# A change to a kernel

A Trainium2 kernel in raw Bass. Each change is traced through the code before it is run; then its result is given, and at the end why.

## The inputs

From the reference program:

~~~python
D_MODEL = 1024
BATCH = 1
SEQ = 256
DEPTH = 1
MEM_LEN = 256
RMS_EPS = 1e-6
SB_HEADS = 16
SB_HEAD_DIM = 64
SB_WIDTH = SB_HEADS * SB_HEAD_DIM
SB_BLOCK = 128
SSM_EXPAND = 2
SSM_INNER = SSM_EXPAND * D_MODEL
SSM_HEAD_DIM = 64
SSM_HEADS = SSM_INNER // SSM_HEAD_DIM
SSM_GROUPS = 4
SSM_STATE = 128
SSM_CONV = 4
SSM_CHUNK = 128
SSM_CONV_DIM = SSM_INNER + 2 * SSM_GROUPS * SSM_STATE
XA_HEADS = 4
XA_HEAD_DIM = D_MODEL // XA_HEADS
FFN_HIDDEN = ((8 * D_MODEL + 767) // 768) * 256
IN_SIZES = (SB_WIDTH, SB_WIDTH, SB_WIDTH, SSM_INNER, SSM_CONV_DIM, SSM_HEADS, D_MODEL, D_MODEL)
IN_WIDTH = 3 * SB_WIDTH + SSM_INNER + SSM_CONV_DIM + SSM_HEADS + 2 * D_MODEL
DEPTH_2 = 2
N_MIXERS = 3
HEAD_DIM = 64
N_MIX_HEADS = 12
MIX_WIDTH = N_MIX_HEADS * HEAD_DIM
N_MEM_HEADS = 4
MEM_WIDTH = N_MEM_HEADS * HEAD_DIM
OUT_WIDTH = MIX_WIDTH + MEM_WIDTH
Q_BLOCK = 128
MLA_Q_RANK = 256
MLA_KV_RANK = 128
MLA_NOPE_DIM = 64
MLA_ROPE_DIM = 32
MLA_V_DIM = 64
ROPE_THETA = 10000.0
def setup_inputs(seed=0):
    out = dict(first_inputs(seed))
    for name, value in second_inputs(seed + 1).items():
        if name != "x":
            out[name + "_2"] = value
    return out
def setup_inputs(seed=0):
    import zlib
    import numpy as np
    out = dict(_drawn_inputs(seed))
    spreads = {}
    factors = {'conv_b': 5.692,
     'g_ssm_norm': 3.977,
     'g_post_mix': 3.158,
     'g_pre_xa': 4.147,
     'g_mem': 2.731,
     'g_post_xa': 3.94,
     'g_pre_ffn': 3.745,
     'g_post_ffn': 5.345,
     'norm_mix_2': 3.481,
     'mem_norm_2': 8.0,
     'mem_q_gain_2': 8.0,
     'mem_k_gain_2': 8.0,
     'fox_q_gain_2': 8.0,
     'fox_k_gain_2': 8.0,
     'mla_qa_norm_2': 8.0,
     'mla_kva_norm_2': 5.242,
     'mla_q_gain_2': 8.0,
     'mla_k_gain_2': 8.0,
     'ffn_conv_b_2': 8.0}
    for name, (base, spread) in spreads.items():
        noise = np.random.default_rng([zlib.crc32(name.encode()), seed]).standard_normal(out[name].shape)
        drawn = base * np.exp(spread * noise) if base else spread * noise
        out[name] = jnp.asarray(drawn.astype(out[name].dtype))
    for name, factor in factors.items():
        out[name] = (out[name] * factor).astype(out[name].dtype)
    return out
~~~

## The kernel

This version passes the check below. Parts that the changes do not touch are left out, as marked.

~~~python
from contextlib import ExitStack
import math
import concourse.bass as bass
from concourse import mybir
F32 = mybir.dt.float32
F32R = mybir.dt.float32r
I32 = mybir.dt.int32
ALU = mybir.AluOpType
ACT = mybir.ActivationFunctionType
AX = mybir.AxisListType.X
P = 128
SEQ = 256
MT = SEQ // P
D = 1024
KD = D // P
# ... lines 16 to 21 left out
SSM_INNER, SSM_HEADS, SSM_HD, SSM_GROUPS, SSM_STATE = 2048, 32, 64, 4, 128
# ... lines 23 to 36 left out
MEM_W = MEM_HEADS * HD
# ... lines 38 to 66 left out
    def __init__(self, nc, ctx, name, known, unit=1):
        self.sem = ctx.enter_context(nc.semaphore(name))
        self.name, self.unit, self.n, self.counts = name, unit, 0, {}
        self.known = known.get(name)
    def at(self, *key):
        assert key not in self.counts, (self.name, key)
        self.n += 1
        self.counts[key] = self.n * self.unit
        return self.sem, self.unit
    def by(self, *key):
        return self.sem, self.unit if self.known is None else self.known[key]
class Kernel:
# ... lines 79 to 90 left out
        self.X_both = self.sb("x", [P, 2, KD, SEQ], F32R)
        self.X = [self.X_both[:, part, :, :] for part in range(2)]
# ... lines 93 to 97 left out
        self.ident, self.ones, self.upto, self.beyond, self.neg_from, self.neg_ones, self.strict, self.causal = (
            self.sb(name, [P, P]) for name in ("ident", "ones", "upto", "beyond", "neg_from", "neg_ones", "strict", "causal"))
# ... lines 100 to 107 left out
        self.bcast = self.sb("bcast", [P, 4, 32])
# ... lines 109 to 114 left out
        self.psum_a, self.psum_b, self.psum_c = (
            self.ctx.enter_context(nc.psum_tensor(n, [P, w], F32)) for n, w in (("psum_a", 1024), ("psum_b", 1024), ("psum_c", 2048)))
        self.stage = self.put("stage", [P, 5, P], y_hi_at)
        half = 4 * KD * SEQ
        self.stick_l = self.put("stick_l", [P, 2, 2, 384], y_hi_at + half)
        self.stick_w = self.put("stick_w", [P, 2, 2, 384], y_lo_at + half)
        self.rows = self.put("rows", [P, 2, 4, 4, P], y_lo_at)
# ... lines 122 to 127 left out
        at = self.top
# ... lines 129 to 138 left out
        self.late = self.put("late", [P, 2, GW], self.memory_kv_at)
# ... lines 140 to 157 left out
        self.both = self.put("ffn_both", [P, 2, 2, SEQ], at + 23040)
# ... lines 159 to 202 left out
    def weights(self):
# ... lines 204 to 212 left out
        def halves(unit, mat, col, n=512, k0=0, first=0):
            for h in range(2):
                block((unit, first + h), mat, k0 + 4 * h, 4, col, n)
        def square(unit, mat, col=0):
# ... lines 217 to 237 left out
        halves("dt", win, C_DT, SSM_HEADS)
# ... lines 239 to 244 left out
        for c in range(2):
            for h in range(2):
                halves(f"ssm{c}", ins["w_br_ssm"][0], 512 * c, k0=KD * h, first=2 * h)
# ... lines 248 to 280 left out
        self.bank = {name: (self.psum_a, self.psum_b)[j % 2] for j, (name, _) in enumerate(UNITS)}
        self.bank["z2"] = self.bank["xo0"] = self.bank["kv2"] = self.psum_a
        self.bank["xo1"] = self.bank["kv2_values"] = self.psum_b
        self.bank["ga0"] = self.bank["ga1"] = self.psum_c[:, 1024:2048]
        self.bank["mla0"], self.bank["mla1"] = self.psum_a, self.psum_b
        self.before = {name: UNITS[j - 2] for j, (name, _) in enumerate(UNITS) if j >= 2}
        del self.before["fmq"], self.before["fvf"]
        self.col_of, at = {}, 0
# ... lines 289 to 293 left out
    def semaphores(self, known):
        def new(name, unit=1):
            s = Signal(self.nc, self.ctx, name, known, unit)
            self.signals.append(s)
            return s
        self.arrived = [new(f"arrived{s}", 16) for s in range(SLOTS)]
        self.x_in = {(m, c): new(f"x_in{m}{c}", 16) for m, c in PARTS}
        self.first_rows, self.rows_in, self.consts_in = (new(n, 16) for n in ("first_rows", "rows_in", "consts_in"))
        self.gain_in, self.mem_in, self.stored = (new(n, 16) for n in ("gain_in", "mem_in", "stored"))
        self.rounded, self.split, self.used = new("rounded"), new("split"), new("used")
        self.rounded_first, self.split_first = new("rounded_first"), new("split_first")
        self.masks, self.cols_turned, self.cols_in, self.scaled_gains = (new(n) for n in ("masks", "cols_turned", "cols_in", "scaled_gains"))
        self.out_act, self.out_dve = new("out_act"), new("out_dve")
        (self.norm_sq_act, self.norm_sq_dve, self.norm_mean, self.norm_root, self.scaled_act, self.scaled_dve, self.turned, self.hi_made,
         self.lo_made) = (new(n) for n in ("norm_sq_act", "norm_sq_dve", "norm_mean", "norm_root", "norm_scaled_act", "norm_scaled_dve", "turned",
                                           "hi_made", "lo_made"))
        self.part_made, self.norm_part, self.post_part = new("part_made"), new("norm_part"), new("post_part")
        self.res_added, self.post_sq_act, self.post_gain_dve, self.post_sums, self.post_mean, self.post_root = (
            new(n) for n in ("res_added", "post_sq_act", "post_gain_dve", "post_sums", "post_mean", "post_root"))
        (self.stick_z, self.stick_min, self.stick_exp, self.stick_ln, self.stick_max, self.stick_logs, self.stick_s, self.stick_wt,
         self.stick_wm, self.stick_o, self.stick_hi, self.stick_lo) = (new("stick_" + n) for n in (
             "z", "min", "exp", "ln", "max", "logs", "s", "wt", "wm", "o", "hi", "lo"))
        self.dt_act, self.dt_dve, self.conv_act, self.conv_dve, self.conv_silu, self.xs_turned, self.xs_act, self.xs_dve = (
            new(n) for n in ("dt_act", "dt_dve", "conv_act", "conv_dve", "conv_silu", "xs_turned", "xs_act", "xs_dve"))
        self.cum_made, self.cum_exp = new("cum_made"), new("cum_exp")
        (self.ssd_rows, self.ssd_cb, self.ssd_bt, self.ssd_bn, self.ssd_xc, self.ssd_xd, self.ssd_cbm, self.ssd_state, self.ssd_state_in,
         self.ssd_off, self.ssd_skip, self.ssd_late, self.ssd_kept, self.ssd_seg, self.ssd_exp, self.ssd_decay, self.ssd_own,
         self.ssd_y) = (new("ssd_" + n) for n in (
             "rows", "cb", "bt", "bn", "xc", "xd", "cbm", "state", "state_in", "off", "skip", "late", "kept", "seg", "exp", "decay",
             "own", "y"))
        self.z_tanh, self.z_read, self.z_gated, self.z_sq, self.z_mean, self.z_root, self.z_norm, self.z_turned, self.z_hi, self.z_lo = (
            new("z_" + n) for n in ("tanh", "read", "gated", "sq", "mean", "root", "norm", "turned", "hi", "lo"))
        self.gate_made = new("gate_made")
        self.merge_made, self.merge_hi, self.merge_lo = (new("merge_" + n) for n in ("made", "hi", "lo"))
        self.rot_step, self.rot_made = new("rot_step"), new("rot_made")
        self.qk_in_v, self.rope_step_pool = new("sm_qk_in_v"), new("hd_rope_pool")
        (self.qk_turned, self.qk_in, self.scored, self.masked, self.peaked, self.peak_in, self.exped, self.inverse, self.normed,
         self.p_turned, self.p_in, self.weighed, self.o_hi, self.o_lo) = (new("sm_" + n) for n in (
             "qk_turned", "qk_in", "scored", "masked", "peaked", "peak_in", "exped", "inverse", "normed", "p_turned", "p_in", "weighed",
             "o_hi", "o_lo"))
        (self.ffn_clear, self.ffn_zero, self.ffn_both, self.ffn_pre, self.ffn_tap, self.ffn_silu, self.ffn_h, self.ffn_hi,
         self.ffn_lo) = (
            new("ffn_" + n) for n in ("clear", "zeroed", "both", "pre", "tap", "silu", "h", "hi", "lo"))
        (self.head_copy_act, self.head_copy_dve, self.head_sq, self.head_sum, self.head_mean, self.head_root, self.fox_gate, self.fox_gate_act,
         self.fox_cum, self.fox_cum_hi, self.fox_cum_lo, self.rope_step, self.rows_scaled, self.p_in_v, self.k_mem_turned, self.k_mem_in,
         self.fox_consts) = (new("hd_" + n) for n in (
             "copy_act", "copy_dve", "sq", "sum", "mean", "root", "gate", "gate_act", "cum", "cum_hi", "cum_lo", "rope", "scaled", "p_in_v",
             "k_mem_turned", "k_mem_in", "fox_consts"))
        self.lat_sq, self.lat_mean, self.lat_root, self.k_r_in, self.q_rope_in, self.k_rope_in, self.up_made, self.up_act, self.up_dve, self.extra_in = (
            new(n) for n in ("lat_sq", "lat_mean", "lat_root", "k_r_in", "q_rope_in", "k_rope_in", "up_made", "up_act", "up_dve", "extra_in"))
# ... lines 344 to 359 left out
def sync_program(k):
# ... lines 361 to 363 left out
    for p, (key, parts) in enumerate(k.pieces):
        s = p % SLOTS
        if p >= SLOTS:
            sp.wait_ge(*k.split.by(*k.pieces[p - SLOTS][0]))
# ... lines 368 to 380 left out
def dve_split(k, n=2):
    dve = k.nc.vector
    for p in range(k.dve_split_at, min(k.dve_split_at + n, len(k.pieces))):
# ... lines 384 to 386 left out
        dve.tensor_tensor(k.w_lo[:, s, 0:size], k.raw[:, s, 0:size], k.w_hi[:, s, 0:size].bitcast(F32),
                          ALU.subtract).then_inc(*k.split.at(*key))
    k.dve_split_at += n
def dve_split_part(k, j, of):
# ... lines 391 to 393 left out
    at = slice(n * j // of, n * (j + 1) // of)
# ... lines 395 to 397 left out
    if j == of - 1:
        t.then_inc(*k.split.at(*key))
# ... lines 400 to 406 left out
    key, last, s, at = half_of(k, k.act_split_at, h)
# ... lines 408 to 411 left out
def dve_split_half(k, h):
    dve = k.nc.vector
    key, _, s, at = half_of(k, k.dve_split_at, h)
    dve.wait_ge(*(k.rounded if h else k.rounded_first).by(*key))
    dve.tensor_tensor(k.w_lo[:, s, at], k.raw[:, s, at], k.w_hi[:, s, at].bitcast(F32), ALU.subtract).then_inc(
        *(k.split if h else k.split_first).at(*key))
    k.dve_split_at += h
def three(k, out_ap, l, r, start, stop):
    pe = k.nc.tensor
    pe.matmul(out_ap, l[0], r[0], start=start, stop=False, skip_group_check=True)
    pe.matmul(out_ap, l[0], r[1], start=False, stop=False, skip_group_check=True)
    return pe.matmul(out_ap, l[1], r[0], start=False, stop=stop, skip_group_check=True)
def piece_of(k, key, nk, n):
    s = k.place[key] % SLOTS
    return [w[:, s, 0:nk * n].rearrange("p (k n) -> p k n", n=n) for w in (k.w_hi, k.w_lo)]
def pe_bank(k, unit):
    pe = k.nc.tensor
    before, engines = k.before.get(unit, ("", ""))
    if "a" in engines:
        pe.wait_ge(*k.out_act.by(before))
    if "v" in engines:
        pe.wait_ge(*k.out_dve.by(before))
def pe_turned(k, unit, act_in, pieces=(0, 1), k0=0, first=True, last=True, after=None, in_halves=False):
    pe, ps = k.nc.tensor, k.bank[unit]
    for half, j in enumerate(pieces):
        pe.wait_ge(*(k.split_first if in_halves else k.split).by(unit, j))
        w = piece_of(k, (unit, j), 4, 512)
        for kt in range(4):
            kk = half * 4 + kt
            if in_halves and kt == 2:
                pe.wait_ge(*k.split.by(unit, j))
            if after:
                pe.wait_ge(*k.lo_made.by(after, kk))
            for c in range(4):
                mm = three(k, ps[:, c * SEQ:(c + 1) * SEQ], [x[:, kt, c * P:(c + 1) * P] for x in w],
                           [x[:, k0 + kk, :] for x in act_in], first and kk == 0 and c % 2 == 0, last and kk == 7)
            if in_halves and kk < 2:
                pe_turn_late(k, after, kk)
        mm.then_inc(*k.used.at(unit, j))
def pe_natural_half(k, ps, key, act_in, n, half, after=None):
    pe = k.nc.tensor
    pe.wait_ge(*k.split.by(*key))
    w = piece_of(k, key, 4, n)
    for kt in range(4):
        kk = half * 4 + kt
# ... lines 457 to 462 left out
def pe_natural(k, unit, act_in, n=512, after=None):
    for half in range(2):
        pe_natural_half(k, k.bank[unit], (unit, half), act_in, n, half, after)
def act_copy_out(k, unit, dst, scale=1.0):
    act, ps = k.nc.scalar, k.bank[unit]
    act.wait_ge(*k.used.by(unit, 1))
    act.activation(dst, tiles_of(ps[:, 0:512], dst.shape[1]), ACT.Copy, scale=scale).then_inc(*k.out_act.at(unit))
def dve_copy_out(k, unit, dst, scale=1.0):
    dve, ps = k.nc.vector, k.bank[unit]
    dve.wait_ge(*k.used.by(unit, 1))
    dve.tensor_scalar(dst, tiles_of(ps[:, 512:1024], dst.shape[1]), scale, None, ALU.mult).then_inc(*k.out_dve.at(unit))
def act_norm(k, tag, src, which=0):
    at = 8 + 4 * which
    k.nc.scalar.activation(k.junk_rows[:, 0, :], src[:, 0, :], ACT.Square, accum_out=k.squares[:, at:at + 1]).then_inc(*k.norm_sq_act.at(tag))
def dve_norm_sums(k, tag, src, which=0):
    dve, at = k.nc.vector, 8 + 4 * which
# ... lines 479 to 484 left out
def pool_norm(k, tag, which=0):
    pool, at = k.nc.gpsimd, 8 + 4 * which
    pool.wait_ge(*k.norm_mean.by(tag))
    pool.tensor_tensor(k.squares[:, at + 2:at + 4], k.squares[:, at:at + 2], k.half_neg[:, 0:2], ALU.pow).then_inc(*k.norm_root.at(tag))
def dve_norm_scale(k, tag, src, which=0):
    dve, at = k.nc.vector, 8 + 4 * which
    dve.wait_ge(*k.norm_root.by(tag))
    dve.tensor_scalar(k.normed_rows[:, 1, :], src[:, 1, :], k.squares[:, at + 3:at + 4], None, ALU.mult).then_inc(*k.scaled_dve.at(tag))
def act_norm_scale(k, tag, src, which=0):
    act, at = k.nc.scalar, 8 + 4 * which
# ... lines 495 to 503 left out
        ps = quarter(k, j)
# ... lines 505 to 509 left out
def pe_turn_by(k, tag, src, diagonal, kd):
    pe = k.nc.tensor
    for j in range(kd):
        ps = quarter(k, j)
        for m in range(MT):
            mm = pe.matmul(ps[:, m * P:(m + 1) * P], src[:, m, j * P:(j + 1) * P], diagonal[:, m, :], start=m == 0, stop=True,
                           skip_group_check=True)
# ... lines 517 to 564 left out
def pe_turn_parts(k, tag, whole=True):
# ... lines 566 to 570 left out
    for j in range(4):
        pe.transpose(quarter(k, j)[:, P:2 * P], k.normed_rows[:, 1, j * P:(j + 1) * P], k.ident[:]).then_inc(*k.turned.at(tag, j))
    for kk in range(2 if whole else 0):
# ... lines 574 to 588 left out
def dve_post_parts(k, tag, og, gain):
    dve, x = k.nc.vector, k.parts
    def rows(m, c):
# ... lines 592 to 627 left out
def dve_cross_post(k, halves):
    dve, x = k.nc.vector, k.parts
    def rows(m, c):
# ... lines 631 to 659 left out
def dve_add_parts(k, key, last):
    dve = k.nc.vector
    for m, c in PARTS:
        dve.wait_ge(*(k.part_made.by(*key, m, c) if (m, c) != (1, 1) else k.used.by(*last)))
        r = k.res[:, m, part(c)]
        dve.tensor_tensor(r, k.psum_c[:, D * m + 512 * c:D * m + 512 * c + 512], r, ALU.add).then_inc(*k.res_added.at(*key, m, c))
# ... lines 666 to 670 left out
    act.activation(ps[1], ps[1], ACT.Square, accum_out=sums[1]).then_inc(*k.out_act.at(unit))
# ... lines 672 to 678 left out
    for unit in units:
# ... lines 680 to 693 left out
def gpsimd_constants(k):
# ... lines 695 to 722 left out
        for at in range(0, P, ROPE):
            pool.dma_start(k.head_cols[at:at + ROPE, c:c + 1],
                           ins[name][0, HD:QK].rearrange("(d a) -> d a", a=1)).then_inc(*k.consts_in.at(name, "rope", at))
    for j, name in enumerate(("dt_bias", "a_log", "d_skip", "fox_b_f_2")):
        n = ins[name].shape[1]
        pool.dma_start(k.bcast[:, j, 0:n], ins[name][0].partition_broadcast(P)).then_inc(*k.consts_in.at(name))
# ... lines 729 to 747 left out
        mm = pe.transpose(ps[:, j * P:j * P + n], k.stage[0:n, j, :], k.ident[0:n, 0:n])
    mm.then_inc(*k.cols_turned.at(tag))
def dve_columns(k, tag, parts, ps):
    dve = k.nc.vector
    first, last = parts[0][0] * P, parts[-1][0] * P + parts[-1][1]
    dve.wait_ge(*k.cols_turned.by(tag))
    dve.tensor_copy(k.cols[:, first:last], ps[:, first:last]).then_inc(*k.cols_in.at(tag))
# ... lines 755 to 767 left out
        mm = pe.matmul(z[:, b, SEQ:384], k.k_t[r, j, P:SEQ], k.q_t[r, j, P:SEQ], start=False, stop=False, skip_group_check=True)
# ... lines 769 to 776 left out
        mm = pe.matmul(z[:, b, SEQ:384], k.neg_from[:], L[:, SEQ:384], start=False, stop=True, skip_group_check=True)
# ... lines 778 to 804 left out
def dve_stick_softplus(k, j):
    dve, z, L = k.nc.vector, stick_z(k, j), k.stick_l[:, j % 2, :, :]
    strict = k.strict[:].unsqueeze(1).unsqueeze(1).to_broadcast([P, 2, 2, P])
# ... lines 808 to 813 left out
def dve_stick_weights(k, j):
    dve = k.nc.vector
    strict = k.strict[:].unsqueeze(1).to_broadcast([P, 2, P])
# ... lines 817 to 824 left out
def pe_stick(k):
    k.nc.tensor.wait_ge(*k.cols_in.by("rest"))
    for unit in ("q0", "q1", "k0", "k1", "v0", "v1"):
# ... lines 828 to 847 left out
    pe_turned(k, "att0", k.Y, pieces=(0,), last=False)
# ... lines 849 to 851 left out
def pe_turned_tail(k):
    pe, ps = k.nc.tensor, k.bank["att0"]
    pe.wait_ge(*k.split.by("att0", 1))
    w = piece_of(k, ("att0", 1), 4, 512)
    for kt in range(4):
# ... lines 857 to 894 left out
def pe_gate_tiles(k):
    pe = k.nc.tensor
    for unit in ("ga0", "ga1"):
        if unit == "ga1":
            pe.wait_ge(*k.out_act.by("ga0"))
        for half in range(2):
            pe.wait_ge(*k.split.by(unit, half))
            w = piece_of(k, (unit, half), 4, 512)
            for kt in range(4):
                kk = half * 4 + kt
                for c in range(4):
                    mm = three(k, k.bank[unit][:, c * SEQ:(c + 1) * SEQ], [x[:, kt, c * P:(c + 1) * P] for x in w],
                               [x[:, kk, :] for x in k.X], kk == 0 and c % 2 == 0, kk == 7)
# ... lines 908 to 911 left out
    act, ps = k.nc.scalar, k.bank[f"ga{c}"]
# ... lines 913 to 919 left out
        m = k.merged[:, 4 * c:4 * c + 4, :]
        act.activation(m, m, ACT.Sigmoid).then_inc(*k.gate_made.at(c))
def act_gate(k, unit, dst, c):
    act, ps = k.nc.scalar, k.bank[unit]
    act.wait_ge(*k.used.by(unit, 1))
    act.activation(dst[:, 4 * c:4 * c + 2, :], tiles_of(ps[:, 0:512], 2), ACT.Sigmoid)
    act.activation(dst[:, 4 * c + 2:4 * c + 4, :], tiles_of(ps[:, 512:1024], 2), ACT.Sigmoid).then_inc(*k.out_act.at(unit))
def dve_att(k, c):
    unit = f"att{c}"
    dve, ps = k.nc.vector, k.bank[unit]
    dve.wait_ge(*k.used.by(unit, 1))
    dve.wait_ge(*k.gate_made.by(c))
    for j in range(2):
        m = k.merged[:, 4 * c + 2 * j:4 * c + 2 * j + 2, :]
        t = dve.tensor_tensor(m, tiles_of(ps[:, 512 * j:512 * j + 512], 2), m, ALU.mult)
    t.then_inc(*k.out_dve.at(unit))
def act_dt(k):
    act = k.nc.scalar
    tmp, a = k.dts[:, 2, :, :], k.bcast[:, 1, :]
    act.preload_act_table_set("natural_log_exp_and_others")
    act.activation(a, a, ACT.Exp).then_inc(*k.dt_act.at("a"))
    act.wait_ge(*k.dt_dve.by("min"))
    act.activation(tmp, tmp, ACT.Exp).then_inc(*k.dt_act.at("exp"))
    act.wait_ge(*k.dt_act.by("exp"))
    act.activation(tmp, tmp, ACT.Ln, bias=1.0).then_inc(*k.dt_act.at("ln"))
def dve_dt(k):
    dve, ps = k.nc.vector, k.bank["dt"]
    dt, adt, tmp = (k.dts[:, j, :, :] for j in range(3))
    dve.wait_ge(*k.used.by("dt", 1))
    for m in range(MT):
        t = dve.tensor_tensor(dt[:, m, :], ps[:, 512 * m:512 * m + SSM_HEADS], k.bcast[:, 0, :], ALU.add)
    t.then_inc(*k.out_dve.at("dt"))
    dve.wait_ge(*k.out_dve.by("dt"))
    dve.tensor_scalar(tmp, dt, 30.0, None, ALU.min).then_inc(*k.dt_dve.at("min"))
    dve.wait_ge(*k.dt_act.by("ln"))
    dve.tensor_tensor(dt, dt, tmp, ALU.max).then_inc(*k.dt_dve.at("dt"))
    dve.wait_ge(*k.dt_dve.by("dt"))
    for m in range(MT):
        dve.scalar_tensor_tensor(out=adt[:, m, :], in0=dt[:, m, :], scalar=-1.0, in1=k.bcast[:, 1, :], op0=ALU.mult,
                                 op1=ALU.mult).then_inc(*k.dt_dve.at("adt", m))
def conv_col(k, name, tap, j):
    at = k.col_of[name] + tap * (XBC // P) + j
    return k.cols[:, at:at + 1]
def act_conv_first(k, unit, u, tile):
    act, ps = k.nc.scalar, k.bank[unit]
    act.wait_ge(*k.used.by(unit, 1))
    for j in range(4):
# ... lines 967 to 972 left out
    for half in range(2):
# ... lines 974 to 976 left out
    dve, ps = k.nc.vector, k.bank[unit]
    for half in range(2):
# ... lines 979 to 989 left out
def pe_turn_back(k, c):
# ... lines 991 to 995 left out
    for j in range(4):
        for m in range(MT):
            at = 1024 * u + 512 * m + j * P
            mm = pe.transpose(k.psum_c[:, at:at + P], k.conv[:, u, j, m * P:(m + 1) * P], k.ident[:])
    mm.then_inc(*k.xs_turned.at(c))
def act_turn_back(k, c):
    act, u = k.nc.scalar, c % 2
    act.wait_ge(*k.xs_turned.by(c))
    act.activation(k.y_n[:, 0, c * GW:(c + 1) * GW], k.psum_c[:, 1024 * u:1024 * u + 512], ACT.Copy).then_inc(*k.xs_act.at(c))
def dve_turn_back(k, c):
    dve, u = k.nc.vector, c % 2
    dve.wait_ge(*k.xs_turned.by(c))
    dve.tensor_copy(k.y_n[:, 1, c * GW:(c + 1) * GW], k.psum_c[:, 1024 * u + 512:1024 * u + 1024]).then_inc(*k.xs_dve.at(c))
def pe_cum(k):
    pe, adt = k.nc.tensor, k.dts[:, 1, :, :]
    pe.wait_ge(*k.dt_dve.by("adt", 1))
    for c in range(MT):
        pe.matmul(k.psum_c[:, 32 * c:32 * c + 32], k.upto[:], adt[:, c, :], start=c == 0, stop=True, skip_group_check=True)
    pe.matmul(k.psum_c[:, 64:96], k.beyond[:], adt[:, 0, :], start=False, stop=True, skip_group_check=True).then_inc(*k.cum_made.at())
def act_cum(k):
    act = k.nc.scalar
    act.wait_ge(*k.cum_made.by())
    act.activation(k.dts[:, 3, :, :], k.psum_c[:, 0:64].rearrange("p (c h) -> p c h", c=MT), ACT.Copy)
    act.activation(k.dts[:, 4, 0, :], k.psum_c[:, 64:96], ACT.Copy).then_inc(*k.cum_exp.at("copied"))
# ... lines 1020 to 1028 left out
def ssd_products(k):
    pe = k.nc.tensor
    for g in range(SSM_GROUPS):
        unit = f"z{g}"
        ps = k.bank[unit]
        if g < 2:
            pe_bank(k, unit)
        for half in range(2):
            pe.wait_ge(*k.split.by(unit, half))
            w = piece_of(k, (unit, half), 4, 512)
            for kt in range(4):
                kk = 4 * half + kt
                for m in range(MT):
                    if g >= 2 and kk == 0:
                        pe.wait_ge(*k.z_read.by(g - 1, m))
                    mm = three(k, ps[:, m * 512:m * 512 + 512], [x[:, kk, m * P:(m + 1) * P] for x in k.X], [x[:, kt, :] for x in w],
# ... lines 1045 to 1048 left out
    for c in range(2):
        unit = f"gs{c}"
# ... lines 1051 to 1056 left out
        for half in range(2):
            pe.wait_ge(*k.split.by(unit, half))
            w = piece_of(k, (unit, half), 4, 512)
            for kt in range(4):
                kk = 4 * half + kt
                for j in range(4):
                    mm = three(k, k.bank[unit][:, j * SEQ:(j + 1) * SEQ], [x[:, kt, j * P:(j + 1) * P] for x in w],
                               [x[:, kk, :] for x in k.X], kk == 0 and j % 2 == 0, kk == 7)
# ... lines 1065 to 1067 left out
def pe_ssd_scores(k, g):
# ... lines 1069 to 1076 left out
    for c in range(MT):
        mm = pe.matmul(cb[:, P * c:P * c + P], k.b_t[:, g, P * c:P * c + P], k.c_t[:, g, P * c:P * c + P], start=c == 0, stop=True,
                       skip_group_check=True)
    mm.then_inc(*k.ssd_cb.at(g))
    pe.transpose(k.psum_b[:, 0:P], k.b_t[:, g, 0:P], k.ident[:]).then_inc(*k.ssd_bt.at(g))
# ... lines 1082 to 1119 left out
def dve_ssd_scores(k, g):
    dve, u = k.nc.vector, g % 2
    dve.wait_ge(*k.ssd_cb.by(g))
    dve.tensor_tensor(k.cb[:, u, :, :], k.psum_b[:, ssd_cb()].rearrange("p (c t) -> p c t", c=MT),
                      k.upto[:].unsqueeze(1).to_broadcast([P, MT, P]), ALU.mult).then_inc(*k.ssd_cbm.at(g))
# ... lines 1125 to 1128 left out
def dve_ssd_late(k, g):
# ... lines 1130 to 1133 left out
    dve.tensor_tensor(k.late[:, u, :].rearrange("p (h d) -> p h d", d=SSM_HD),
                      k.psum_b[:, 512:512 + GW].rearrange("p (h d) -> p h d", d=SSM_HD),
                      eac[:, 1, g * GH:g * GH + GH].unsqueeze(2).to_broadcast([P, GH, SSM_HD]), ALU.mult).then_inc(*k.ssd_late.at(g))
# ... lines 1137 to 1139 left out
    dve.tensor_tensor(x_1, x_1, k.late[:, u, :], ALU.add).then_inc(*k.ssd_kept.at(g))
# ... lines 1141 to 1165 left out
def dve_ssd_decay(k, n):
# ... lines 1167 to 1170 left out
    dve.tensor_tensor(r, r, k.cb[:, g % 2, c, :].unsqueeze(1).to_broadcast([P, 4, P]), ALU.mult).then_inc(*k.ssd_decay.at(g, c, q))
# ... lines 1172 to 1178 left out
        at = 512 * c + (4 * q + h) * SSM_HD
        mm = pe.matmul(k.psum_c[:, at:at + SSM_HD], k.rows[:, g % 2, 2 * c + q, h, :], k.xc[:, g % 2, c, 4 * q + h, :],
                       start=q == 0 and h == 0, stop=True, skip_group_check=True)
    mm.then_inc(*k.ssd_own.at(g, c, q))
def dve_ssd_own(k, n):
    (g, c, q), dve = ssd_steps()[n], k.nc.vector
    if q:
# ... lines 1186 to 1188 left out
        dve.tensor_tensor(x_c, k.psum_c[:, 512 * c:512 * c + 512], x_c, ALU.add).then_inc(*k.ssd_y.at(g, c))
# ... lines 1190 to 1299 left out
def gpsimd_ssd(k):
    k.nc.gpsimd.wait_ge(*k.used.by("att1", 1))
    k.nc.gpsimd.wait_ge(*k.dt_dve.by("adt", 1))
# ... lines 1303 to 1310 left out
    unit, act, u = f"z{g}", k.nc.scalar, g % 2
# ... lines 1312 to 1317 left out
    unit, dve, u = f"z{g}", k.nc.vector, g % 2
# ... lines 1319 to 1362 left out
    at = k.col_of["g_ssm_norm"] + g * 4 + j
    return [y[:, g * 4 + j, :] for y in k.Y], k.psum_c[:, 1024 * (g % 2) + j * SEQ:1024 * (g % 2) + (j + 1) * SEQ], k.cols[:, at:at + 1]
def act_z_turn(k, g):
    act = k.nc.scalar
    act.wait_ge(*k.z_turned.by(g))
    for j in range(4):
        (hi, _), src, gain = z_part(k, g, j)
        act.activation(hi, src, ACT.Copy, scale=gain).then_inc(*k.z_hi.at(g, j))
def dve_z_turn(k, g):
    dve = k.nc.vector
    for bank in range(2):
# ... lines 1374 to 1378 left out
def pe_ssm(k, c):
    pe, unit = k.nc.tensor, f"ssm{c}"
    pe_bank(k, unit)
    for g in range(SSM_GROUPS):
        pe.wait_ge(*k.split.by(unit, g))
# ... lines 1384 to 1386 left out
        for kt in range(4):
# ... lines 1388 to 1391 left out
def dve_ssm_merge(k, c):
    unit, dve = f"ssm{c}", k.nc.vector
    dve.wait_ge(*k.used.by(unit, 3))
    dve.wait_ge(*k.out_act.by(f"gs{c}"))
    for j in range(2):
# ... lines 1397 to 1403 left out
        dve.tensor_tensor(k.X[1][:, tiles, :], g, k.X[0][:, tiles, :].bitcast(F32), ALU.subtract).then_inc(*k.merge_lo.at(c, j))
def act_ssm_merge(k, c):
    act = k.nc.scalar
    for j in range(2):
        tiles = slice(4 * c + 2 * j, 4 * c + 2 * j + 2)
        act.wait_ge(*k.merge_made.by(c, j, "sum"))
        act.activation(k.X[0][:, tiles, :], k.gate_s[:, tiles, :], ACT.Copy).then_inc(*k.merge_hi.at(c, j))
def dve_rotary(k):
    dve = k.nc.vector
    ang, kk, red, posf = (k.rot[:, j, :, :] for j in range(4))
# ... lines 1414 to 1446 left out
def dve_peaks(k, i, b, peak, causal):
    dve, sc = k.nc.vector, score_of(k, b)
    dve.wait_ge(*k.scored.by(i, b))
    if causal:
        d = sc[:, 0:384].rearrange("p (b t) -> p b t", t=P)[:, 0:3:2, :]
        dve.tensor_tensor(d, d, k.causal[:].unsqueeze(1).to_broadcast([P, 2, P]), ALU.add).then_inc(*k.masked.at(i, b))
        dve.wait_ge(*k.masked.by(i, b))
    for m, (lo, hi) in enumerate(row_parts(causal)):
# ... lines 1455 to 1461 left out
    for m, (lo, hi) in enumerate(row_parts(causal)):
        act.activation(prob[:, b, lo:hi], sc[:, lo:hi], ACT.Exp, bias=peak[:, b, m:m + 1],
                       accum_out=total[:, b, m:m + 1]).then_inc(*k.exped.at(i, b, m))
def dve_normalize(k, i, b, prob, total, causal):
# ... lines 1466 to 1469 left out
    for m, (lo, hi) in enumerate(row_parts(causal)):
        dve.tensor_scalar(prob[:, b, lo:hi], prob[:, b, lo:hi], total[:, b, m:m + 1], None, ALU.mult).then_inc(*k.normed.at(i, b, m))
def pe_turn_prob(k, i, b, prob, causal):
    pe, ps = k.nc.tensor, k.psum_c[:, 512 * b:512 * b + 512]
    pe.wait_ge(*k.normed.by(i, b, 1))
    for j, at in enumerate([0, P, SEQ] if causal else [0, SEQ, P, SEQ + P]):
        mm = pe.transpose(ps[:, j * P:(j + 1) * P], prob[:, b, at:at + P], k.ident[:])
    mm.then_inc(*k.p_turned.at(i, b))
def act_turn_prob(k, i, b, prob_t, causal):
    act, n = k.nc.scalar, 384 if causal else 512
    act.wait_ge(*k.p_turned.by(i, b))
    act.activation(prob_t[:, b, 0:n], k.psum_c[:, 512 * b:512 * b + n], ACT.Copy).then_inc(*k.p_in.at(i, b))
def pe_weigh(k, b, at, values, prob_t, causal):
    pe = k.nc.tensor
    o = k.psum_c[:, 1024 + 512 * b + at:1024 + 512 * b + at + SEQ]
    pe.matmul(o, values[0], prob_t[:, b, 0:SEQ], start=at == 0, stop=False, skip_group_check=True)
    if causal:
        return pe.matmul(o[:, P:SEQ], values[1], prob_t[:, b, SEQ:384], start=False, stop=True, skip_group_check=True)
    return pe.matmul(o, values[1], prob_t[:, b, SEQ:512], start=False, stop=True, skip_group_check=True)
def turned_tiles(k, unit, act_in, half):
    pe, ps = k.nc.tensor, k.bank[unit]
    pe.wait_ge(*k.split.by(unit, half))
    w = piece_of(k, (unit, half), 4, 512)
    for kt in range(4):
        kk = 4 * half + kt
        for c in range(4):
            mm = three(k, ps[:, c * SEQ:(c + 1) * SEQ], [x[:, kt, c * P:(c + 1) * P] for x in w], [x[:, kk, :] for x in act_in],
                       kk == 0 and c % 2 == 0, kk == 7)
        if kt == 3:
            mm.then_inc(*k.used.at(unit, half))
        yield
def pe_cross_scores(k, i):
    pe = k.nc.tensor
    for unit in (f"qx{i}", f"kx{i}"):
        pe.wait_ge(*k.out_act.by(unit))
        pe.wait_ge(*k.out_dve.by(unit))
    for b in range(2):
# ... lines 1507 to 1509 left out
        for m in range(MT):
            for kt in tiles:
                mm = pe.matmul(score_of(k, b)[:, SEQ * m:SEQ * m + SEQ], k.qx[:, kt, m * P:(m + 1) * P], k.kx[:, kt, :],
                               start=m == 0 and kt == tiles[0], stop=kt == tiles[1], skip_group_check=True)
# ... lines 1514 to 1531 left out
def pe_cross(k):
    pe = k.nc.tensor
    take(turned_tiles(k, "qx1", k.X, 0), 4)
    pe_cross_scores(k, 0)
    qx1 = turned_tiles(k, "qx1", k.X, 1)
# ... lines 1537 to 1543 left out
    take(natural_tiles(k, k.bank["xo0"], ("xo0", 0), k.X, 512, 0, 4, 0, KD), 4)
# ... lines 1545 to 1547 left out
    xo1 = natural_tiles(k, k.bank["xo1"], ("xo1", 0), k.X, 512, 0, 4, 0, KD)
# ... lines 1549 to 1553 left out
    take(natural_tiles(k, k.bank["xo0"], ("xo0", 1), k.X, 512, 4, 4, 0, KD), 4)
    pe_turn(k, "mem2")
    take(natural_tiles(k, k.bank["xo1"], ("xo1", 1), k.X, 512, 4, 4, 0, KD, part_of=("xo", 0, 1)), 4)
def cross_out(k, i, b):
    kt = 4 * i + 2 * b
    return [x[:, kt:kt + 2, :] for x in k.X], k.psum_c[:, 1024 + 512 * b:1536 + 512 * b].rearrange("p (j t) -> p j t", j=2)
# ... lines 1560 to 1576 left out
def act_cross_out(k, i):
    act, key = k.nc.scalar, ("xa", i)
    for b in range(2):
        (hi, _), o = cross_out(k, i, b)
        act.wait_ge(*k.weighed.by(key, b))
        act.activation(hi, o, ACT.Copy).then_inc(*k.o_hi.at(key, b))
# ... lines 1583 to 1595 left out
def dve_cross_out(k, i):
    dve, key = k.nc.vector, ("xa", i)
    for b in range(2):
        (hi, lo), o = cross_out(k, i, b)
        dve.wait_ge(*k.o_hi.by(key, b))
        dve.tensor_tensor(lo, o, hi.bitcast(F32), ALU.subtract).then_inc(*k.o_lo.at(key, b))
# ... lines 1602 to 1607 left out
def pe_ffn_clear(k, tag, norm):
# ... lines 1609 to 1611 left out
    for bank in range(4):
        mm = pe.matmul(k.psum_c[:, 512 * bank:512 * bank + 512], k.zero[:], k.X[0][:, 0:2, :].rearrange("p k t -> p (k t)"),
                       start=True, stop=False, skip_group_check=True)
    mm.then_inc(*k.ffn_zero.at(tag))
def pe_gate_up(k, tag, h, after=None):
    pe, ps, key = k.nc.tensor, ffn_ps(k, h), (tag, "gu", h)
    pe.wait_ge(*k.split.by(*key))
    w = piece_of(k, key, KD, SEQ)
    if h >= 2:
        pe.wait_ge(*k.ffn_both.by(tag, h - 2, 1))
    for kt in range(KD):
        if after:
            pe.wait_ge(*k.lo_made.by(after, kt))
        for j in range(2):
            hi, lo = (x[:, kt, j * P:(j + 1) * P] for x in w)
            pe.matmul(ps[:, 512 * j:512 * j + 512].rearrange("p (n t) -> p n t", n=2), hi, k.X_both[:, :, kt, :], start=kt == 0,
                      stop=False, skip_group_check=True)
            mm = pe.matmul(ps[:, 512 * j:512 * j + SEQ], lo, k.X[0][:, kt, :], start=False, stop=kt == KD - 1, skip_group_check=True)
    mm.then_inc(*k.used.at(*key))
def pe_down(k, tag, h):
    pe, u, key = k.nc.tensor, h % 2, (tag, "dn", h)
    pe.wait_ge(*k.split.by(*key))
    w = [x[:, 0, :] for x in piece_of(k, key, 1, D)]
    pe.wait_ge(*k.ffn_lo.by(tag, h))
    for m in range(MT):
        for n in range(2):
            mm = three(k, k.psum_c[:, D * m + 512 * n:D * m + 512 * n + 512], [x[:, u, m * P:(m + 1) * P] for x in k.hid],
                       [x[:, 512 * n:512 * n + 512] for x in w], False, True)
            if h == FT - 1 and (m, n) != (1, 1):
                mm.then_inc(*k.part_made.at(tag, m, n))
    mm.then_inc(*k.used.at(*key))
def ffn_col(k, name, layer, tap, j, h):
    at = k.col_of[name] + (layer * 6 + tap * 2 + j if name == "ffn_conv_w_2" else layer * 2 + j) * FT + h
    return k.cols[:, at:at + 1]
def act_hidden(k, tag, h, layer):
# ... lines 1647 to 1649 left out
    if layer is None:
        act.wait_ge(*k.ffn_both.by(tag, h, 0))
        act.activation(k.pre[:, u, 0, :], k.both[:, u, 0, :], ACT.Silu).then_inc(*k.ffn_pre.at(tag, h, 0))
        return
    for j in range(2):
        act.wait_ge(*k.ffn_both.by(tag, h, j))
        act.activation(k.pre[:, u, j, :], k.both[:, u, j, :], ACT.Identity, scale=ffn_col(k, "ffn_conv_w_2", layer, 2, j, h),
                       bias=ffn_col(k, "ffn_conv_b_2", layer, 0, j, h)).then_inc(*k.ffn_pre.at(tag, h, j))
    act.wait_ge(*k.ffn_tap.by(tag, h, 2, 0))
    act.activation(k.pre[:, u, 0, :], k.pre[:, u, 0, :], ACT.Silu).then_inc(*k.ffn_silu.at(tag, h))
def dve_hidden(k, tag, h, layer):
    dve, u, ps = k.nc.vector, h % 2, ffn_ps(k, h)
    halves = h != FT - 3
    dve.wait_ge(*k.used.by(tag, "gu", h))
    for j in range(2):
        dve.tensor_reduce(k.both[:, u, j, :], ps[:, 512 * j:512 * j + 512].rearrange("p (n t) -> p t n", n=2), AX,
                          ALU.add).then_inc(*k.ffn_both.at(tag, h, j))
    if halves:
        dve_split_part(k, 0, 2)
    dve.wait_ge(*k.ffn_pre.by(tag, h, 0))
    if layer is None:
        dve.wait_ge(*k.ffn_both.by(tag, h, 1))
        dve.tensor_tensor(k.h32[:, u, :], k.both[:, u, 1, :], k.pre[:, u, 0, :], ALU.mult).then_inc(*k.ffn_h.at(tag, h))
    else:
        for d, j in ((1, 0), (1, 1), (2, 0), (2, 1)):
            if d == 2:
                dve.wait_ge(*k.ffn_tap.by(tag, h, 1, j))
            elif j == 1:
                dve.wait_ge(*k.ffn_pre.by(tag, h, 1))
            dve.scalar_tensor_tensor(out=k.pre[:, u, j, d:], in0=k.both[:, u, j, :SEQ - d],
                                     scalar=ffn_col(k, "ffn_conv_w_2", layer, 2 - d, j, h), in1=k.pre[:, u, j, d:],
                                     op0=ALU.mult, op1=ALU.add).then_inc(*k.ffn_tap.at(tag, h, d, j))
        dve.wait_ge(*k.ffn_silu.by(tag, h))
# ... lines 1683 to 1695 left out
def pe_ffn(k, tag, norm):
# ... lines 1697 to 1699 left out
    for h in range(1, FT):
# ... lines 1701 to 1703 left out
        if tag == "ffn" and h == 5:
            pe.wait_ge(*k.ffn_both.by(tag, 4, 1))
# ... lines 1706 to 1739 left out
def dve_head_sums(k, key, sums, squares):
    dve = k.nc.vector
    for m in range(MT):
        dve.wait_ge(*k.head_sq.by(key, m))
        dve.tensor_reduce(sums[:, m, :], squares(m), AX, ALU.add).then_inc(*k.head_sum.at(key, m))
# ... lines 1745 to 1756 left out
def pe_out_last(k, layer, kt):
    pe = k.nc.tensor
    for m, c in PARTS:
        key = ("out", layer, c, 0)
        mm = three(k, (k.psum_a, k.psum_b)[c][:, 512 * m:512 * m + 512], [y[:, kt, m * P:(m + 1) * P] for y in k.Y],
                   [x[:, kt, :] for x in piece_of(k, key, 4, 512)], False, True)
        mm.then_inc(*(k.used.at(*key) if m else k.part_made.at("out", layer, m, c)))
def act_memory_norm(k):
# ... lines 1765 to 1770 left out
    act.activation(k.ident_r[:], k.ident[:], ACT.Copy)
# ... lines 1772 to 1774 left out
    for at in (0, 32, 64, 96):
        t = act.activation(k.sel[at:at + HEADS, :], k.ident[at:at + HEADS, at:at + HEADS], ACT.Copy)
# ... lines 1777 to 1781 left out
def pool_memory_norm(k):
# ... lines 1783 to 1785 left out
    for m in range(MT):
        pool.tensor_tensor(split_heads(k.k_mem_rows[:, m, :], HD), split_heads(k.memory_kv[:, m, 0:MEM_W], HD),
                           k.memory_rstd[:, m, :].unsqueeze(2).to_broadcast([P, MEM_HEADS, HD]), ALU.mult).then_inc(*k.rows_scaled.at("mem_k", m))
def pe_memory_keys(k):
    pe = k.nc.tensor
    pe.wait_ge(*k.rows_scaled.by("mem_k", MT - 1))
    for j in range(2):
        for m in range(MT):
            at = SEQ * j + P * m
            mm = pe.transpose(k.psum_a[:, at:at + P], k.k_mem_rows[:, m, P * j:P * j + P], k.ident[:])
    mm.then_inc(*k.k_mem_turned.at())
def act_memory(k, h):
    act, ps = k.nc.scalar, k.bank[("kv2", "kv2_values")[h]]
# ... lines 1799 to 1801 left out
    dve, ps = k.nc.vector, k.bank[("kv2", "kv2_values")[h]]
# ... lines 1803 to 1813 left out
    act, ps = k.nc.scalar, k.bank[unit]
# ... lines 1815 to 1823 left out
    dve, ps = k.nc.vector, k.bank[unit]
# ... lines 1825 to 1829 left out
    _, n, at = fox_rows(k, unit)
# ... lines 1831 to 1837 left out
def pool_fox_rows(k, unit):
    pool = k.nc.gpsimd
    dst, n, at = fox_rows(k, unit)
# ... lines 1841 to 1845 left out
    for m in range(MT):
        x = split_heads(dst[:, m, :], HD)
        pool.tensor_tensor(x, x, sums[:, m, :].unsqueeze(2).to_broadcast([P, n // HD, HD]), ALU.mult).then_inc(*k.rows_scaled.at(unit, m))
# ... lines 1849 to 1880 left out
def pe_fox_cum(k):
    pe, ps, logf = k.nc.tensor, fox_turn_bank(k), k.gate[:, 0, :, :]
# ... lines 1883 to 1885 left out
    pe.matmul(ps[0:HEADS, P:SEQ], logf[:, 1, :], k.upto[:], start=False, stop=True, skip_group_check=True).then_inc(*k.fox_cum.at())
# ... lines 1887 to 1892 left out
    for at in (0, 64):
# ... lines 1894 to 1898 left out
    for at in (32, 96):
# ... lines 1900 to 1907 left out
        self.before = ("fox", n - 1)
# ... lines 1909 to 1930 left out
    pe, x, ps = k.nc.tensor, FoxPair(k, n), fox_turn_bank(k)
# ... lines 1932 to 1937 left out
    for j, rows in enumerate((x.q, x.kk)[:1 if x.memory else 2]):
# ... lines 1939 to 1950 left out
def pe_fox_scores(k, n):
# ... lines 1952 to 1956 left out
    for m, (lo, hi) in enumerate(x.parts):
        for b in range(2):
            r = slice(64 * b, 64 * b + 64)
            mm = pe.matmul(x.score[b][:, lo:hi], x.queries[r, P * m:P * m + P], x.keys[r, 0:hi - lo], start=m == 0, stop=x.memory,
                           skip_group_check=True)
# ... lines 1962 to 1965 left out
    for lo, hi in x.parts:
# ... lines 1967 to 1971 left out
        for at in (0, SEQ):
            mm = pe.matmul(x.score[b][:, at:at + P], k.ident_r[:], k.causal_r[:], start=False, stop=True, skip_group_check=True)
        mm.then_inc(*k.scored.at(x.key, b))
def dve_fox_peaks(k, n):
    dve, x = k.nc.vector, FoxPair(k, n)
    for b in range(2):
        dve.wait_ge(*k.scored.by(x.key, b))
        for m, (lo, hi) in enumerate(x.parts):
            dve.tensor_reduce(k.fpeak[:, x.u, b, m:m + 1], x.score[b][:, lo:hi], AX, ALU.max, negate=True).then_inc(*k.peak_in.at(x.key, b, m))
# ... lines 1981 to 1986 left out
        for m, (lo, hi) in enumerate(x.parts):
            act.activation(x.prob[:, b, lo:hi], x.score[b][:, lo:hi], ACT.Exp, bias=k.fpeak[:, x.u, b, m:m + 1],
                           accum_out=k.ftotal[:, x.u, b, m:m + 1]).then_inc(*k.exped.at(x.key, b, m))
def dve_fox_normalize(k, n, pair=FoxPair):
    dve, x = k.nc.vector, pair(k, n)
    for b in range(2):
# ... lines 1993 to 1996 left out
        for m, (lo, hi) in enumerate(x.parts):
            dve.tensor_scalar(x.prob[:, b, lo:hi], x.prob[:, b, lo:hi], total[:, m:m + 1], None, ALU.mult).then_inc(*k.normed.at(x.key, b, m))
# ... lines 1999 to 2002 left out
        for j, at in enumerate([0, SEQ, P, SEQ + P] if x.memory else [0, P, SEQ]):
# ... lines 2004 to 2039 left out
    for unit in ("fmq", "fvf", "fu0", "fu1", "fu2", "fv0"):
# ... lines 2041 to 2047 left out
        for half in range(2):
            yield from natural_tiles(k, k.bank[unit], (unit, half), k.X, FOX_TAIL if unit == "fvf" else 512, 4 * half, 4, 0, KD)
    for c, unit in enumerate(("fu2", "fv0")):
# ... lines 2051 to 2053 left out
def natural_tiles(k, ps, key, act_in, n, k0, nk, first, count, rounds=False, after=None, part_of=None):
    pe = k.nc.tensor
    pe.wait_ge(*k.split.by(*key))
    w = piece_of(k, key, nk, n)
    last = (first - 1) % KD if rounds else first + count - 1
    for kt in range(nk):
        kk = k0 + kt
# ... lines 2061 to 2070 left out
def take(stream, n):
    for _ in range(n):
        next(stream)
# ... lines 2074 to 2282 left out
    for unit in ("fmq", "fu0", "fu1", "fu2"):
# ... lines 2284 to 2287 left out
    act, ps, sums = k.nc.scalar, k.bank["mla0"], k.squares[:, 0:4]
    act.wait_ge(*k.used.by("mla0", 1))
    for j, (at, n) in enumerate(((0, Q_RANK), (Q_RANK, KV_RANK))):
# ... lines 2291 to 2294 left out
    at = Q_RANK + KV_RANK
# ... lines 2296 to 2309 left out
    act, ps, root = k.nc.scalar, k.bank["mla0"], k.squares[:, 4:8]
# ... lines 2311 to 2349 left out
def dve_rope_keys(k):
# ... lines 2351 to 2359 left out
    dve.tensor_tensor(k.k_r[:, :, 16:32].unsqueeze(2), tmp[2], tmp[3], ALU.add).then_inc(*k.rope_step.at("k", "turned"))
# ... lines 2361 to 2405 left out
def dve_up_means(k, g):
    dve, sums = k.nc.vector, k.mla_rstd[:, 1, g, :, :]
    dve.wait_ge(*k.head_sq.by("mla_k", g))
    dve.tensor_reduce(sums, k.lat_sq_rows[:, :, 4 * QK:4 * QK + SEQ].rearrange("p m (h d) -> p m h d", d=HD), AX, ALU.add).then_inc(
# ... lines 2410 to 2412 left out
    dve.tensor_tensor(sums, sums, k.extra[:, :].unsqueeze(2).to_broadcast([P, MT, 4]), ALU.add).then_inc(*k.head_sum.at("mla_k", g, "all"))
# ... lines 2414 to 2420 left out
def dve_up_keys(k, g):
# ... lines 2422 to 2424 left out
    dve.tensor_tensor(k.k_nope[:, :, g, :].rearrange("p m (h d) -> p m h d", d=HD), up_keys(k)[:, :, :, 0:HD],
                      k.mla_rstd[:, 1, g, :, :].unsqueeze(3).to_broadcast([P, MT, 4, HD]), ALU.mult).then_inc(*k.up_dve.at("k", g))
# ... lines 2427 to 2435 left out
def act_lat_memory(k):
    act, ps = k.nc.scalar, k.psum_b
    act.wait_ge(*k.used.by("mla1", 0))
    rows = ps[:, :].rearrange("p (m n) -> p m n", m=MT)[:, :, 0:MEM_W]
    act.activation(k.mem_q[:, :, :], rows, ACT.Copy).then_inc(*k.head_copy_act.at("mla1"))
    act.activation(k.lat_sq_rows[:, :, 4 * QK:4 * QK + MEM_W], rows, ACT.Square).then_inc(*k.out_act.at("mla1"))
# ... lines 2442 to 2524 left out
def pe_lat_scores(k, n):
# ... lines 2526 to 2532 left out
    for m, (lo, hi) in enumerate(x.parts):
        for b in range(2):
            r = slice(64 * b, 64 * b + 64)
            mm = pe.matmul(x.score[b][:, lo:hi], x.queries[r, P * m:P * m + P], x.keys[r, 0:hi - lo], start=m == 0, stop=x.memory,
                           skip_group_check=True)
# ... lines 2538 to 2541 left out
    for m, (lo, hi) in enumerate(x.parts):
        for b in range(2):
            r = slice(64 * b + 32 * x.j, 64 * b + 32 * x.j + 32)
            pe.matmul(x.score[b][:, lo:hi], x.rope[0][r, P * m:P * m + P], x.rope[1][r, 0:hi - lo], start=False, stop=False,
                      skip_group_check=True)
# ... lines 2547 to 2571 left out
def mla_products(k):
# ... lines 2573 to 2576 left out
    for g in range(3):
# ... lines 2578 to 2580 left out
        pe.wait_ge(*k.split.by("up", g))
# ... lines 2582 to 2598 left out
def lat_out(k, c, half):
# ... lines 2600 to 2605 left out
    pe.wait_ge(*k.split.by(*key))
# ... lines 2607 to 2803 left out
def tensor_program(k):
    pe, A, B = k.nc.tensor, k.psum_a, k.psum_b
    pe.wait_ge(*k.first_rows.by("g_pre_mix", 0))
    pe.wait_ge(*k.masks.by("ident"))
    pe_columns(k, "first", [(0, 8)], B)
    pe.wait_ge(*k.cols_in.by("first"))
    pe_turn_parts(k, "mix", False)
    for unit in ("q0", "q1", "k0", "k1"):
        pe_bank(k, unit)
        pe_turned(k, unit, k.X, after="mix" if unit == "q0" else None, in_halves=unit == "q0")
    for unit in ("v0", "v1"):
        pe_bank(k, unit)
        pe_natural(k, unit, k.X)
    pe.wait_ge(*k.rows_in.by("mla_kva_norm_2", 4))
    pe_columns(k, "rest", column_tiles(k), k.psum_c)
    pe.wait_ge(*k.masks.by("freq", 15))
    pe_stick(k)
    pe_turned(k, "att1", k.Y)
    pe_bank(k, "dt")
    pe_natural(k, "dt", k.X, SSM_HEADS)
    for unit in ("bc0", "bc1"):
        pe_bank(k, unit)
        pe_turned(k, unit, k.X)
    pe_cum(k)
    for c in range(4):
        pe_bank(k, f"xs{c}")
        pe_turned(k, f"xs{c}", k.X)
        if c == 1:
            pe.wait_ge(*k.cum_exp.by("copied"))
        if c:
            pe_turn_back(k, c - 1)
    pe_ssd(k)
    for c in range(2):
        pe_ssm(k, c)
    for half in range(2):
        pe.wait_ge(*k.merge_lo.by(half, 1))
        for unit in ("mix0", "mix1"):
            if half == 0:
                pe_bank(k, unit)
            pe_natural_half(k, k.bank[unit], (unit, half), k.X, 512, half)
    pe_turn(k, "mem")
    for unit in ("kx0", "kx1"):
        pe_bank(k, unit)
        pe_turned(k, unit, k.Y, after="mem" if unit == "kx0" else None)
    pe_turn(k, "xa")
    for unit in ("vx0", "vx1"):
        pe_bank(k, unit)
        pe_natural(k, unit, k.Y)
    pe_bank(k, "qx0")
    pe_turned(k, "qx0", k.X, after="xa")
    pe_bank(k, "qx1")
# ... lines 2855 to 2868 left out
def scalar_program(k):
# ... lines 2870 to 2873 left out
    act.wait_ge(*k.cols_in.by("first"))
    act_norm_scales(k, "mix")
    act_turn(k, "mix", k.X, col["g_pre_mix"], halves=HALVES)
# ... lines 2877 to 2940 left out
    act_turn(k, "xa", k.X, col["g_pre_xa"])
# ... lines 2942 to 2963 left out
    act_turn(k, "pre_ffn", k.X, col["g_pre_ffn"])
# ... lines 2965 to 2968 left out
    for layer, (mixer, tag) in enumerate(((act_fox, "fox"), (act_mla, "mla"))):
        act_norm_scales(k, tag)
        act_turn(k, tag, k.X, col["norm_mix_2"] + KD * layer)
# ... lines 2972 to 2985 left out
def vector_program(k):
# ... lines 2987 to 2990 left out
    dve.wait_ge(*k.cols_in.by("first"))
# ... lines 2992 to 3008 left out
    for c, a, b in GAIN_PRODUCTS:
        dve.tensor_tensor(k.head_cols[:, c:c + 1], k.head_cols[:, a:a + 1], k.head_cols[:, b:b + 1],
                          ALU.mult).then_inc(*k.scaled_gains.at(c, "both"))
# ... lines 3012 to 3151 left out
~~~

## The check

Each version is built for the chip and then run in the instruction-level simulator with its race detector on. The run must end, and the outputs must be finite and agree with the reference within bounds. A version can fail by a data race, a semaphore race, a deadlock, NaN or inf, wrong values, a read of memory that it has not written, or a refusal by the build. The simulator fills memory that was never written with NaN and refuses most reads of bytes that still belong to an earlier tile.

## Change 1, to the kernel above

~~~diff
--- before.py
+++ after.py
@@ -1624,9 +1624,10 @@
             pe.wait_ge(*k.lo_made.by(after, kt))
         for j in range(2):
             hi, lo = (x[:, kt, j * P:(j + 1) * P] for x in w)
-            pe.matmul(ps[:, 512 * j:512 * j + 512].rearrange("p (n t) -> p n t", n=2), hi, k.X_both[:, :, kt, :], start=kt == 0,
-                      stop=False, skip_group_check=True)
-            mm = pe.matmul(ps[:, 512 * j:512 * j + SEQ], lo, k.X[0][:, kt, :], start=False, stop=kt == KD - 1, skip_group_check=True)
+            out = ps[:, 512 * j:512 * j + SEQ]
+            pe.matmul(out, lo, k.X[0][:, kt, :], start=kt == 0, stop=False, skip_group_check=True)
+            mm = pe.matmul(out.unsqueeze(1).to_broadcast([P, 2, SEQ]), hi, k.X_both[:, :, kt, :], start=False, stop=kt == KD - 1,
+                           skip_group_check=True)
     mm.then_inc(*k.used.at(*key))
 def pe_down(k, tag, h):
     pe, u, key = k.nc.tensor, h % 2, (tag, "dn", h)
@@ -1662,8 +1663,7 @@
     halves = h != FT - 3
     dve.wait_ge(*k.used.by(tag, "gu", h))
     for j in range(2):
-        dve.tensor_reduce(k.both[:, u, j, :], ps[:, 512 * j:512 * j + 512].rearrange("p (n t) -> p t n", n=2), AX,
-                          ALU.add).then_inc(*k.ffn_both.at(tag, h, j))
+        dve.tensor_copy(k.both[:, u, j, :], ps[:, 512 * j:512 * j + SEQ]).then_inc(*k.ffn_both.at(tag, h, j))
     if halves:
         dve_split_part(k, 0, 2)
     dve.wait_ge(*k.ffn_pre.by(tag, h, 0))
~~~

### Trace

1. Hunk one, `pe_gate_up`. The 512-column product into `ps[:, 512*j:512*j+512]` followed by a 256-column product becomes a 256-column `lo` product first, then a 512-column `hi` product whose output is `out.unsqueeze(1).to_broadcast([P, 2, SEQ])`. Touched: two PSUM banks of `ffn_ps(k, h)`, and the flags `start`/`stop`. Hunk two, `dve_hidden`. `tensor_reduce` over n becomes `tensor_copy` of `ps[:, 512*j:512*j+SEQ]` into `k.both[:, u, j, :]`; the increment `ffn_both.at(tag, h, j)` stays.

2. Waits and increments. PE waits `split.by(*key)`, for h >= 2 `ffn_both.by(tag, h - 2, 1)`, and with `after` set `lo_made.by(after, kt)`, all ahead of the j loop. `X[0]` and `X_both` at kt are read behind those waits, as before. `mm` is now the `hi` product, still the last instruction issued in the loop, and `mm.then_inc(*k.used.at(*key))` follows it. The Trainium skill's TensorE page states that matmuls complete in program order, so `used` covers every product. No count changes.

3. Reuse of the banks. At h=2 the first write waits for `ffn_both(tag, 0, 1)`, the second DVE read of h=0. Could the j=0 read still be running? `tensor_copy` j=0 precedes j=1 on the strict-FIFO DVE queue, exactly where the two reductions stood, and the awaited increment comes from j=1. The same key guards the same or fewer bytes. The body of `ffn_ps` is left out, so its bank numbers cannot be restated, but the footprint lies within the old one.

4. Are columns 256..511 of each bank still wanted? The printed readers are the two lines of `dve_hidden`; the new copy reads 0..255 only. Lines 1683 to 1695 are left out. No printed read of unwritten columns remains.

5. Bits at the first trip, kt=0, j=0. The `lo` product has `start=True`: bits of the bank are cleared, columns 0..255 take lo·x_hi and their bits are set. The `hi` product has `start=False`, so it should add. At j=1 the same happens at offset 512, another bank, so j=0's bits survive. At kt=3 both products have `start=False`; at kt=7 only `stop` differs on the last. The reordering keeps `start` off the doubled output, so the flags are consistent.

6. Shapes and operands. `X_both[:, :, kt, :]` is [P, 2, 256], 512 moving columns, within the limit; the output pattern is [P, 2, 256] with steps 0 and 1, inside one bank. Partitions come from dim 0 with an ordinary step. `tensor_copy` has one PSUM input and an SBUF output, both legal for VectorE. The Trainium skill does not state a build rule against a zero step in a matmul's output, nor a permission.

7. Does the repeated output accumulate twice? For column t the `hi` product names address t for n=0 (hi·x_hi) and again for n=1 (hi·x_lo). The intended sum needs the second visit to read what the first visit just wrote. The skill's PSUM page describes adding where the bit is set, element by element; it gives no case of one instruction visiting an address twice. If the instruction's output is evaluated as a whole, both visits start from the value before the instruction and the later one remains.

8. Numbers for that second reading. Before kt=0's `hi` product, column t holds lo·x_hi. After it, n=0 would write lo·x_hi + hi·x_hi and n=1 writes lo·x_hi + hi·x_lo over it. The dominant hi·x_hi term is lost at every one of the eight kt trips. `both` then holds only sums of correction terms, finite and tiny, and the gate and up values are far from the reference. Under sequential accumulation the total equals the old one: lo·x_hi + hi·x_hi + hi·x_lo, merely in another order.

9. Consequences downstream: `k.both` feeds `ACT.Silu` and `ALU.mult` for the first FFN, and `scale=ffn_col(...)` for the others. Nothing in these lines restores a lost term. The loss would not produce NaN, since every address read was written by the `lo` product.

10. Weighing. Ordering, bits, bounds and semaphores all close on the page. The single exposed point is `to_broadcast` as an accumulating output, whose double visit no printed line secures. Wrong values are the leading forecast, through the lost hi·x_hi term; a refusal of the zero-step output is second, and a pass with true element-by-element accumulation remains possible.

Verdict before the run: it gives wrong values (chance of passing: 36 in 100).

### Result

The version was refused by the build.

~~~text
AssertionError: Matmult output 0 (psum_a): the access pattern [[1024, 128], [0, 2], [1, 256]] ([step, count] pairs, steps in elements) names some elements more than once. No semaphore wait can go between two writes of one instruction, and bass does not define which of them stays (an accumulating DMA loses additions). Name each element once, or split the instruction into several, each waiting for the one before to complete.
  line 354, in emit: tensor_program(k)
  line 2862, in tensor_program: pe_ffn(k, "ffn", "pre_ffn")
  line 1698, in pe_ffn: pe_gate_up(k, tag, 0, norm)
  line 1629, in pe_gate_up: mm = pe.matmul(out.unsqueeze(1).to_broadcast([P, 2, SEQ]), hi, k.X_both[:, :, kt, :], start=False, stop=kt == KD - 1,
~~~

## Trying a fix

Step 7 found the double visit: in the message's pattern on `psum_a`, [0, 2] is the `to_broadcast` pair and [1, 256] is `SEQ`, so each of 256 columns is named twice. The repair splits the `hi` product into two products, each naming every column once.

~~~diff
--- before.py
+++ after.py
@@ -1627,6 +1627,6 @@
             out = ps[:, 512 * j:512 * j + SEQ]
             pe.matmul(out, lo, k.X[0][:, kt, :], start=kt == 0, stop=False, skip_group_check=True)
-            mm = pe.matmul(out.unsqueeze(1).to_broadcast([P, 2, SEQ]), hi, k.X_both[:, :, kt, :], start=False, stop=kt == KD - 1,
-                           skip_group_check=True)
+            pe.matmul(out, hi, k.X[0][:, kt, :], start=False, stop=False, skip_group_check=True)
+            mm = pe.matmul(out, hi, k.X[1][:, kt, :], start=False, stop=kt == KD - 1, skip_group_check=True)
     mm.then_inc(*k.used.at(*key))
 def pe_down(k, tag, h):
~~~

Each output now names its columns once, and the three products per tile add in PSUM as `three` does elsewhere. The `lo` product keeps `start` at `kt == 0`, and the last product still carries `used`, so no count changes. The copy reads only written columns. The remaining risks are the left-out lines 1683 to 1695, should they read columns 256 to 511, and a slightly different rounding order; both look small. Chance of passing: 91 in 100.

The patched version passed the check.

The run confirms that the split output builds and that the reordered sum in PSUM stays within the bounds; the patched version was not run on a chip. The patch cures the fault and adds no wait. The doubled accumulation stays, as two 256-column products, and so does the `tensor_copy`; given up is the single 512-column `hi` product over `X_both`. The printed lines show no second matmul output with a broadcast.

## Why change 1 failed

The deciding rule comes from the message: one instruction's output names each element once, because no semaphore wait fits between its two writes. The Trainium skill's DMA page gives the like rule for a DMA destination. Before the change, `.rearrange("p (n t) -> p n t", n=2)` gave the two halves distinct columns, and `tensor_reduce` with `ALU.add` summed them on VectorE.

On a chip. The build refuses this version, so no program exists and nothing reaches a chip.

The trace in hindsight. Step 10's forecast was wrong, and step 6 prepared it. Step 6 wrote the output pattern with "steps 0 and 1, inside one bank" and left open whether the build takes a zero step there; step 10 then ranked refusal second. That put a run's arithmetic ahead of the question whether the builder accepts an output that names elements twice. The printed line shows it: `to_broadcast([P, 2, SEQ])` stands in the output position, 512 names over 256 elements. Every other printed `to_broadcast` whose use is shown is an input; the two `strict` views are used in lines left out.

Steps 7 and 8 found the right place, but built the forecast on one reading, that the later visit stays. No printed line settles which reading holds for a matmul, and the message says that bass does not define which of the two writes stays. Step 8's claim that `both` holds only finite, tiny sums rests on that reading, as does the lost term in step 9, and no run shows either. Step 8's other sum, in the order lo·x_hi, hi·x_hi, hi·x_lo, is what the patched version computes with separate products, and it passed. The waits of step 2 and the start bits of step 5 play no part in the refusal. Step 10's "all close on the page" also says too much, since the body of `ffn_ps` and lines 1683 to 1695 are left out, as steps 3 and 4 note.

To carry over. When a change gives an instruction's output a new access pattern, multiply out the output's counts and compare them with the distinct elements named; a matmul output that names some elements more than once, as a step of 0 with a count above 1 does, is refused by this builder, whatever sum was intended.
